# A change to a kernel

A Trainium2 kernel in raw Bass. Each change is traced through the code before it is run; then its result is given, and at the end why.

## The inputs

From the reference program:

~~~python
D_MODEL = 1024
BATCH = 1
SEQ = 512
DEPTH = 2
N_EVEN = (DEPTH + 1) // 2
N_ODD = DEPTH // 2
DN_ALPHA = (2 * DEPTH) ** 0.25
DN_BETA = (8 * DEPTH) ** -0.25
LN_EPS = 1e-5
RWKV_WIDTH = D_MODEL // 2
RWKV_HEAD_DIM = 64
RWKV_HEADS = RWKV_WIDTH // RWKV_HEAD_DIM
W_LORA = 64
A_LORA = 64
G_LORA = 128
RWKV_GN_EPS = 64e-5
RWKV_COLS = 3 * RWKV_WIDTH + W_LORA + A_LORA + G_LORA
RWKV_SPLITS = [RWKV_WIDTH, 2 * RWKV_WIDTH, 3 * RWKV_WIDTH, 3 * RWKV_WIDTH + W_LORA, 3 * RWKV_WIDTH + W_LORA + A_LORA]
LRU_WIDTH = D_MODEL // 2
LRU_BLOCKS = 8
LRU_BLOCK = LRU_WIDTH // LRU_BLOCKS
LRU_C = 8.0
LRU_CONV = 4
EVEN_IN = RWKV_COLS + 2 * LRU_WIDTH
EVEN_MIX = RWKV_WIDTH + LRU_WIDTH
CONF_WIDTH = D_MODEL // 2
CONF_CONV = 31
SSM_INNER = D_MODEL
SSM_HEAD_DIM = 64
SSM_HEADS = SSM_INNER // SSM_HEAD_DIM
SSM_GROUPS = 2
SSM_HEADS_PER_GROUP = SSM_HEADS // SSM_GROUPS
SSM_STATE = 128
SSM_CONV = 4
SSM_CHUNK = 128
SSM_XBC = SSM_INNER + 2 * SSM_GROUPS * SSM_STATE
N_MEM = 256
~~~

The reference program's inputs, by name, type and shape:

~~~text
x: float32 [1, 512, 1024]
mem: float32 [1, 256, 1024]
ev_w_in: float32 [1, 1024, 2816]
ev_mu: float32 [1, 1792]
ev_w0: float32 [1, 512]
ev_w2: float32 [1, 64, 512]
ev_a0: float32 [1, 512]
ev_a2: float32 [1, 64, 512]
ev_g2: float32 [1, 128, 512]
ev_k_k: float32 [1, 512]
ev_k_a: float32 [1, 512]
ev_r_k: float32 [1, 8, 64]
ev_gn_g: float32 [1, 512]
ev_gn_b: float32 [1, 512]
ev_lru_conv_w: float32 [1, 4, 512]
ev_lru_conv_b: float32 [1, 512]
ev_lru_wa: float32 [1, 8, 64, 64]
ev_lru_ba: float32 [1, 512]
ev_lru_wx: float32 [1, 8, 64, 64]
ev_lru_bx: float32 [1, 512]
ev_lru_lam: float32 [1, 512]
ev_w_out: float32 [1, 1024, 1024]
od_w_in: float32 [1, 1024, 3600]
od_cf_conv_w: float32 [1, 31, 512]
od_cf_conv_b: float32 [1, 512]
od_cf_ln_g: float32 [1, 512]
od_cf_ln_b: float32 [1, 512]
od_ssm_conv_w: float32 [1, 4, 1536]
od_ssm_conv_b: float32 [1, 1536]
od_dt_bias: float32 [1, 16]
od_a_log: float32 [1, 16]
od_d_skip: float32 [1, 16]
od_ssm_norm_g: float32 [1, 1024]
od_w_out: float32 [1, 1536, 1024]
xa_wq: float32 [2, 1024, 1024]
xa_wk: float32 [2, 1024, 1024]
xa_wv: float32 [2, 1024, 1024]
xa_wo: float32 [2, 1024, 1024]
ffn_w1: float32 [2, 1024, 4096]
ffn_w2: float32 [2, 4096, 1024]
ln_mix_g: float32 [2, 1024]
ln_mix_b: float32 [2, 1024]
ln_mem_g: float32 [2, 1024]
ln_mem_b: float32 [2, 1024]
ln_ffn_g: float32 [2, 1024]
ln_ffn_b: float32 [2, 1024]
~~~

## The kernel

This version passes the check below. Parts that the changes do not touch are left out, as marked.

~~~python
from collections import deque
from contextlib import ExitStack
import concourse.bass as bass
from concourse import mybir
F32 = mybir.dt.float32
F32R = mybir.dt.float32r
ALU = mybir.AluOpType
ACT = mybir.ActivationFunctionType
AX_X = mybir.AxisListType.X
P = 128
T = 512
D = 1024
KD = D // P
NT = T // P
MEM = 256
HALF = 512
CHUNK = 1024
W_SLOTS = 3
PAD = 4
PW = PAD + T
ALPHA = 4.0 ** 0.25
# ... lines 22 to 25 left out
QUARTERS = 4
# ... lines 27 to 29 left out
SC = 128
NSC = T // SC
CONF_TAPS = 31
POOL_TAPS = 14
DVE_TAPS = CONF_TAPS - POOL_TAPS - 1
CP = 32
# ... lines 36 to 39 left out
PLACE1 = [(("cgate", "cval")[_i % 2], _i // 2) for _i in range(8)] + [("dtin", 0)] + [("xbc", _i) for _i in range(12)] + \
# ... lines 41 to 48 left out
FIRST = {}
_n = 0
for _name, _count in STREAM:
    FIRST[_name] = _n
# ... lines 53 to 58 stand in the diff
             ("ccw", CONF_TAPS * 4), ("ccb", 4), ("clg", 4), ("clb", 4),
             ("scw", 48), ("scb", 12), ("sng", 8), ("dsk", 8), ("lng", 48), ("lnb", 48), ("dtb", 1), ("alog", 1)]
VEC = {}
_n = 0
for _name, _count in VEC_TILES:
# ... lines 64 to 66 left out
TILES = []
for _l in range(2):
    if _l == 0:
# ... lines 70 to 74 left out
            TILES += [(f"rz0_{_v}", 2 if _v < 5 else 1), (f"rz1_{_v}", 2 if _v < 5 else 1)]
        TILES += [("rgt0", 2), ("rtw0", 2), ("rgt1", 2), ("rtw1", 2), ("rg", 4), ("rat0", 2), ("rrho0", 2), ("rat1", 2),
                  ("rrho1", 2)]
        TILES += [("rst", 4), ("ro", 4)]
# ... lines 79 to 95 stand in the diff
    for _q in range(QUARTERS):
        TILES += [(f"up{_l}_{_q}", 8), (f"down{_l}_{_q}", 8)]
    if _l == 0:
        TILES += [("lnt0_2", 8)]
BANK = {}
AFTER = {}
TILE_OWNER = []
_made = {}
# ... lines 104 to 111 stand in the diff
        BANK[_name, _i] = _b
# ... lines 113 to 122 stand in the diff
    _kind = _name.rstrip("0123456789_")
    FAMILY[_name] = _kind
    BEFORE.setdefault(_name, _seen.get(_kind, 0))
# ... lines 126 to 135 stand in the diff
    if FAMILY[_name] in GROUP:
        _n += 1
        MADE[GROUP[FAMILY[_name]]].append(_n)
def build(nc, x_tok, x_feat, mem_feat, weights, vectors, lora, lru_w, ln_rows, out):
    with ExitStack() as ctx:
        base = (nc.sbuf_base + 31) // 32 * 32
        place = {"at": base}
        def sb(name, shape, dt=F32, at=None):
            size = 4
            for n in shape[1:]:
                size *= n
            if at is None:
                at = place["at"]
                place["at"] = at + (size + 31) // 32 * 32
            return nc.alloc_sbuf_tensor_at(name, shape, dt, offset=at)
# ... lines 151 to 156 left out
        act_hi = sb("act_hi", [P, 12, T], F32R)
        act_lo = sb("act_lo", [P, 12, T], F32R)
        aux_at = place["at"]
# ... lines 160 to 170 left out
        ident = sb("ident", [P, P])
        ones = sb("ones", [P, P])
# ... lines 173 to 182 left out
        identr = sb("identr", [P, P], F32R, at=eye2_at)
        causal = sb("causal", [P, NSC, SC], at=eye2_at + P * 4)
        causalr = sb("causalr", [P, T], F32R, at=eye2_at + P * 4)
        m_scan = sb("m_scan", [P, T])
        small = sb("small", [P, 256])
        lnst = sb("lnst", [P, NT, 12])
        lnmv = sb("lnmv", [P, NT, 2])
# ... lines 190 to 195 stand in the diff
        lru_at = place["at"]
        lru_sb = sb("lru_sb", [P, 8, P])
        p0 = sb("p0", [P, 22, PW], at=aux_at)
# ... lines 199 to 205 left out
        NBT = [pair("nbt0", h_at, 0), pair("nbt1", h_at, 1)]
# ... lines 207 to 220 left out
        SLOT0 = [2, 3, 0, 1, 4, 5, 6, 7]
# ... lines 222 to 239 left out
        p1 = sb("p1", [P, 29, PW], at=aux_at)
        after_p1 = (aux_at + 29 * PW * 4 + 31) // 32 * 32
        cu = sb("cu", [P, 4, CP + T], at=after_p1)
        cacc = sb("cacc", [P, 4, T], at=after_p1 + 4 * (CP + T) * 4)
        cacc2 = sb("cacc2", [P, 2, T], at=gb_at + 4096)
        sconv = sb("sconv", [P, 2, T], at=after_p1 + 4 * (CP + T) * 4 + 8192)
        cprod = sb("cprod", [P, 2, T], at=lru_at)
        sdt = sb("sdt", [16, 2, T], at=lora_at)
# ... lines 248 to 255 stand in the diff
        xdtd = sb("xdtd", [P, 2, HALF], at=h_at + 12288)
        bt = sb("bt", [P, NSC, 256], at=gb_at)
        cbt = sb("cbt", [P, 2, T], at=gb_at + 4096)
        csq = sb("csq", [P, 4, T], at=after_p1)
        mts = sb("mts", [P, 4, T], at=after_p1)
        spill = nc.dram_tensor("spill", [P, NT, D], F32).ap()
        stm = sb("stm", [P, 4, NSC, 16])
        def mt(n):
            return mts[:, n % 4]
        def xdt(c):
# ... lines 266 to 272 stand in the diff
        def S(name):
            if name not in sems:
                sems[name] = ctx.enter_context(nc.semaphore(name))
            return sems[name]
# ... lines 277 to 279 left out
        def bank(stg, i):
            return ps[BANK[stg, i]]
        def of(stg, suffix, n):
            return S(FAMILY[stg] + suffix), BEFORE[stg] + n
        def made(kind, n):
            return S("mixer_mm"), MADE[kind][n - 1]
# ... lines 286 to 294 left out
        def _(sp):
# ... lines 296 to 305 left out
            for c in range(2, N_CHUNKS):
                if c >= W_SLOTS:
                    sp.wait_ge(S("w_split"), c - W_SLOTS + 1)
                sp.dma_start(w_raw[:, c % W_SLOTS], weights[SOURCE[c]]).then_inc(landed[c % W_SLOTS], 16)
# ... lines 310 to 312 left out
                if c in ln_at:
# ... lines 314 to 318 left out
                    sp.dma_start(gb[:], ln_rows[n:n + 1].to_broadcast([P, 2, D])).then_inc(S("gb_in"), 16)
# ... lines 320 to 336 left out
        def _(pool):
# ... lines 338 to 353 left out
            pool.tensor_scalar(center[:], bdones[:], -1.0 / RD, None, ALU.mult).then_inc(S("pool_step"), 1)
            fill.n += 1
            pool.wait_ge(S("pool_step"), fill.n)
            pool.tensor_tensor(center[:], center[:], ident[:], ALU.add).then_inc(S("pool_step"), 1)
# ... lines 358 to 390 left out
            pool.memset(small[:, 250:251], GN_EPS).then_inc(S("masks"), 1)
# ... lines 392 to 411 left out
            pool.wait_ge(*made("rprod", 10))
            clear(yt_(0, 2), 0)
            pool.wait_ge(*made("rprod", 20))
            clear(yt_(1, 2), 0)
            for j in range(4):
                pool.wait_ge(S("lru_out"), 2 * j + 2)
                pool.tensor_tensor(lc[:, j], lc[:, j], li[:, j], ALU.mult).then_inc(S("l_gx"), 1)
                if j in (1, 2):
                    for b in range(2):
                        pool.wait_ge(*made("rz", 4 * j - 2 + 2 * b))
                        clear(yt_(b, j + 2), 0)
            for b in range(2):
                pool.wait_ge(*made("ryt", 9 + b))
# ... lines 425 to 429 left out
            fill(m_scan[:].rearrange("p (c t) -> p c t", t=SC)[:, :, 0:1], 0.0)
            fill(causal[:], 0.0)
            sel(causal[:], ALU.is_ge, 0, [[0, NSC], [1, SC]], -1, -1e30)
# ... lines 433 to 440 stand in the diff
                    pool.tensor_tensor(cacc2[:, j % 2], cacc2[:, j % 2], cprod[:, added % 2], ALU.add)\
                        .then_inc(S("c_add"), 1)
                    pool.wait_ge(S("c_add"), added)
            pool.wait_ge(S("h_out"), 16)
            pool.wait_ge(S("s_dtee"), 1)
            for n in range(6):
                c, q = divmod(n, 2)
                pool.wait_ge(S("sxt_out"), n + 1)
                if n >= 2:
                    pool.wait_ge(*made("sst", n - 1))
                cols = slice(q * 512, q * 512 + 512)
                pool.tensor_tensor(xdtd[:, q].rearrange("p (h v) -> p h v", v=64),
                                   xdt(c)[:, cols].rearrange("p (h v) -> p h v", v=64),
                                   bc(stm[:, 2, c, 8 * q:8 * q + 8], 64), ALU.mult).then_inc(S("s_xdtd"), 1)
        @block.tensor
        def _(pe):
            def take(stg, i):
                if AFTER[stg, i]:
                    pe.wait_ge(*out_sem(*AFTER[stg, i]))
                return bank(stg, i)
            def mm3(o, whi, wlo, xhi, xlo, first, last):
# ... lines 462 to 468 stand in the diff
                    s = c % W_SLOTS
                    if k == 0:
                        banks[i] = take(*place[i]) if place else take(stg, i)
                        pe.wait_ge(S("w_split"), c + 1)
                    cols = slice(k * P, k * P + P)
                    last = mm3(banks[i][:, 0:n], w_hi[:, s, cols], w_lo[:, s, cols], xhi[:, k, 0:n], xlo[:, k, 0:n],
                               k == 0, k == KD - 1)
                    if k == KD - 1:
                        last.then_inc(S("chunk_done"), 1)
                first = 0
                if ready:
                    for k in range(KD + 1):
                        if k < KD:
                            pe.wait_ge(*ready(k))
                            piece(0, k)
                        if k:
                            piece(1, k - 1)
                    first = 2
                for i in range(first, count):
                    if i in between:
# ... lines 489 to 494 stand in the diff
                    o = [take(stg, half * tiles + t) for t in range(tiles)]
                    c0 = FIRST[stg] + half * n_half
                    def product(k, t):
                        s, kk = (c0 + k // 2) % W_SLOTS, k % 2
                        cols = slice(kk * HALF, kk * HALF + HALF)
# ... lines 500 to 503 left out
                    for i in range(n_half - together):
                        pe.wait_ge(S("w_split"), c0 + i + 1)
                        for k in (2 * i, 2 * i + 1):
                            if between and half == 0 and k in between:
                                between[k]()
                            if ready and half == 0:
                                pe.wait_ge(*ready(k))
# ... lines 511 to 514 left out
                    for t in range(tiles):
                        for k in range(kts - 2 * together, kts):
                            if ready and half == 0 and t == 0:
                                pe.wait_ge(*ready(k))
# ... lines 519 to 530 left out
            def low_rank(b):
                if b:
                    pe.wait_ge(S("r_ops"), 1)
                else:
                    pe.wait_ge(S("r_lora"), 2)
                    pe.wait_ge(S("masks"), 1)
# ... lines 537 to 720 left out
            def even_back():
                pe.wait_ge(S("ro_out"), 2 * NT)
                for jj in range(4):
# ... lines 724 to 726 left out
                    last.then_inc(S("mixer_mm"), 1)
            def lru():
                pe.wait_ge(S("l_conv"), 4)
                for j in range(4):
                    for m in range(2):
                        o = take("lru", 2 * j + m)
                        pe.matmul(o[:], lru_sb[:, 4 * m + j], lc[:, j], start=True, stop=True)\
                            .then_inc(S("mixer_mm"), 1)
            def even_mixer():
                def project(n):
                    feature_major(IN0[n][0], IN0[n][1], act_hi, act_lo, T,
                                  ready=(lambda k: (S("x_split"), k // 2 + 1)) if n == 0 else None)
# ... lines 739 to 760 left out
                for b in range(2):
                    pe.wait_ge(*out_sem(f"rz{b}_5", 1))
                    transitions(b, 0)
                even_output()
                for b in range(2):
                    transitions(b, 1)
                scan()
# ... lines 768 to 794 stand in the diff
            def dt_tokens():
                pe.wait_ge(S("s_acum"), 1)
                for m in range(2):
# ... lines 798 to 800 left out
                    last.then_inc(S("mixer_mm"), 1)
            def dt_last():
                o = take("slast", 0)
                pe.wait_ge(*out_sem("stok", 2))
                pe.matmul(o[:, 0:64], lastrow[:], stm[:, 1].rearrange("p c h -> p (c h)"), start=True, stop=True)\
                    .then_inc(S("mixer_mm"), 1)
            def values_to_tokens(c):
                pe.wait_ge(S("s_conv"), 8)
                for q in range(2):
                    o = take("sxt", 2 * c + q)
                    for j in range(4):
                        last = pe.transpose(o[:, j * P:j * P + P],
                                            p1[:, XS + 4 * q + j, PAD + c * SC:PAD + c * SC + SC], ident[:])
                    last.then_inc(S("mixer_mm"), 1)
            def keys_to_tokens():
                pe.wait_ge(S("s_conv"), 12)
                for q in range(2):
# ... lines 818 to 823 left out
                    last.then_inc(S("mixer_mm"), 1)
                for g in range(2):
                    o = take("scb", g)
                    for c in range(NSC):
                        cols = slice(PAD + c * SC, PAD + c * SC + SC)
                        last = pe.matmul(o[:, c * SC:c * SC + SC], p1[:, BS + g, cols], p1[:, CS + g, cols],
                                         start=True, stop=True)
                    last.then_inc(S("mixer_mm"), 1)
            def chunk_states(c):
                pe.wait_ge(*out_sem("sbt", c // 2 + 1))
                for g in range(2):
                    pe.wait_ge(S("s_xdtd"), 2 * c + g + 1)
                    o = take("sst", 2 * c + g)
                    pe.matmul(o[:], bt[:, c, g * P:g * P + P], xdtd[:, g], start=True, stop=True)\
                        .then_inc(S("mixer_mm"), 1)
            def from_states(c):
                for g in range(2):
                    pe.wait_ge(*out_sem("sst", 2 * c - 2 + g + 1))
                    o = take("yoff", 2 * c - 2 + g)
                    pe.matmul(o[:], p1[:, CS + g, PAD + c * SC:PAD + c * SC + SC], prev[:, c - 1, g * HALF:g * HALF + HALF],
                              start=True, stop=True).then_inc(S("mixer_mm"), 1)
            def channel_mean():
                o = take("cmean", 0)
                for j in range(4):
# ... lines 848 to 875 stand in the diff
                        pe.wait_ge(S("s_mt"), hd + 1)
                        for c in range(NSC):
                            rows = slice(64 * q, 64 * q + 64)
                            cols = slice(c * SC, c * SC + SC)
                            pe.matmul(o[rows, cols], xdt(c)[:, hd * 64:hd * 64 + 64], mt(hd)[:, cols],
                                      start=(c == 0), stop=False, skip_group_check=True)
                    pe.wait_ge(S("yoff_out"), 4 + hp // 4 + 1)
                    for c in range(1, NSC):
# ... lines 884 to 891 stand in the diff
                n = 3 * l + which
                for t in range(NT):
                    if t < NT - 1:
# ... lines 895 to 902 left out
            def attention(l):
# ... lines 904 to 912 left out
                for hp in range(2):
                    for t in range(NT):
                        o = take(f"s{l}", 4 * hp + t)
                        tok = slice(t * P, t * P + P)
                        for q in range(2):
                            hd = 2 * hp + q
# ... lines 919 to 946 left out
            def mlp(l):
                for q in range(QUARTERS):
                    feature_major(f"up{l}_{q}", 8, act_hi, act_lo, T,
                                  ready=(lambda k: of(f"lnt{l}_1", "_out", k + 1)) if q == 0 else None)
                    token_major(f"down{l}_{q}", NT, KD, aux_hi, aux_lo,
                                ready=lambda k, q=q: of(f"up{l}_{q}", "_lo", k + 1), by_token=q == QUARTERS - 1)
            for l in range(2):
                if l == 0:
# ... lines 955 to 969 stand in the diff
                if l == 0:
                    to_features(0, 2)
        @block.scalar
        def _(act):
            n_split = [0]
            n_step = [0]
            def step(ins):
                n_step[0] += 1
                ins.then_inc(S("act_step"), 1)
                act.wait_ge(S("act_step"), n_step[0])
            counts = {"in_out": 14}
            def done(ins, name):
                counts[name] = counts.get(name, 0) + 1
                ins.then_inc(S(name), 1)
                act.wait_ge(S(name), counts[name])
            def split(upto):
                while n_split[0] < min(upto, N_CHUNKS):
                    c = n_split[0]
                    s = c % W_SLOTS
                    act.wait_ge(landed[s], 16 * (c // W_SLOTS + 1))
                    if c >= W_SLOTS:
                        act.wait_ge(S("chunk_done"), c - W_SLOTS + 1)
                    act.activation(w_hi[:, s], w_raw[:, s], ACT.Copy).then_inc(S("w_hi_done"), 1)
                    n_split[0] += 1
# ... lines 994 to 1008 left out
            def gates(b):
                if b:
                    act.wait_ge(S("r_ops"), 1)
                for j in range(2):
                    act.wait_ge(*made("rlora", 4 * b + j + 1))
# ... lines 1014 to 1244 left out
            def conf_product(n):
                j, k = divmod(n, POOL_TAPS)
                src = cu[:, j, CP - (CONF_TAPS - 1) + k:CP - (CONF_TAPS - 1) + k + T]
                added = (POOL_TAPS - 1) * j + k
                if k == 0:
                    act.wait_ge(S("cval_out"), j + 1)
# ... lines 1251 to 1257 left out
            def conf_first(j):
                act.wait_ge(S("cval_out"), j + 1)
                act.wait_ge(*out_sem(*AFTER["cacc", j]))
                at = CP - (CONF_TAPS - 1) + POOL_TAPS
                done(act.activation(bank("cacc", j)[:], cu[:, j, at:at + T], ACT.Identity, bias=V("ccb", j),
                                    scale=V("ccw", 4 * POOL_TAPS + j)), "c_first")
            def ssd_first(m):
                if m >= 2:
# ... lines 1266 to 1271 stand in the diff
            for i in range(29):
                chunk("in1", i)
                stg, n = PLACE1[i]
                if stg == "cgate":
                    done(act.activation(p1[:, 4 + n, PAD:PW], bank(stg, n)[:], ACT.Sigmoid), "cgate_out")
                elif stg == "dtin":
                    done(act.activation(p1[0:16, DT, PAD:PW], bank(stg, n)[0:16], ACT.Identity,
                                        bias=vec[0:16, VEC["dtb"]:VEC["dtb"] + 1]), "dtin_out")
# ... lines 1280 to 1290 left out
                if i == 8:
                    raw = p1[0:16, DT, PAD:PW]
                    step(act.activation(sdt[:, 0], raw, ACT.Abs))
# ... lines 1294 to 1375 stand in the diff
                if i == 7:
                    memory(1)
            attention(1)
            mlp(1)
        @block.vector
        def _(dve):
            n_split = [0]
            n_step = [0]
            def step(ins, lag=0):
                n_step[0] += 1
                ins.then_inc(S("dve_step"), 1)
                if n_step[0] > lag:
                    dve.wait_ge(S("dve_step"), n_step[0] - lag)
            counts = {}
            def done(ins, name):
                counts[name] = counts.get(name, 0) + 1
                ins.then_inc(S(name), 1)
                dve.wait_ge(S(name), counts[name])
            def f(ap):
                return ap.bitcast(F32)
            def split(upto):
                while n_split[0] < min(upto, N_CHUNKS):
                    c = n_split[0]
                    s = c % W_SLOTS
                    dve.wait_ge(S("w_hi_done"), c + 1)
                    dve.tensor_tensor(w_lo[:, s], w_raw[:, s], f(w_hi[:, s]), ALU.subtract).then_inc(S("w_split"), 1)
                    n_split[0] += 1
# ... lines 1403 to 1408 left out
            def tt(o, a, b_, op):
                return dve.tensor_tensor(o, a, b_, op)
            def stt(o, a, s, b_, op0, op1):
                return dve.scalar_tensor_tensor(out=o, in0=a, scalar=s, in1=b_, op0=op0, op1=op1)
            MUL, ADD, SUB = ALU.mult, ALU.add, ALU.subtract
# ... lines 1414 to 1422 left out
            def scaled_keys(b):
                for j in range(2):
                    ins = dve.tensor_scalar(NBT[b][:, j], p0[:, 4 + 2 * b + j, PAD:PW], V("kk", 2 * b + j), None, MUL)
# ... lines 1426 to 1805 left out
            def conf_sum(j):
                dve.wait_ge(S("c_add"), (POOL_TAPS - 1) * (j + 1))
                done(tt(cacc[:, j], bank("cacc", j)[:], cacc2[:, j % 2], ADD), "cacc_out")
            def ssd_conv(m):
                x_, d_ = bank("xbc", m), sconv[:, m % 2]
                dve.wait_ge(S("s_first"), m + 1)
                for k in range(1, 4):
                    ins = stt(d_[:, k:T], x_[:, 0:T - k], V("scw", 12 * (3 - k) + m), d_[:, k:T], MUL, ADD)
                    if k < 3:
                        step(ins)
# ... lines 1816 to 1823 stand in the diff
                for q in range(2):
                    dve.wait_ge(*made("sxt", 2 * c + q + 1))
                    done(tt(by_head(xdt(c)[:, q * HALF:q * HALF + HALF]), by_head(bank("sxt", 2 * c + q)[:]),
                            bc(stm[:, 0, c, 8 * q:8 * q + 8], 64), MUL), "sxt_out")
            def next_state(c):
                for g in range(2):
                    dve.wait_ge(*out_sem("sst", 2 * c - 2 + g + 1))
                    cols = slice(g * HALF, g * HALF + HALF)
                    nxt = by_head(prev[:, c, cols])
                    step(tt(nxt, by_head(prev[:, c - 1, cols]), bc(stm[:, 3, c, 8 * g:8 * g + 8], 64), MUL))
                    dve.wait_ge(*made("sst", 2 * c + g + 1))
                    done(tt(nxt, nxt, by_head(bank("sst", 2 * c + g)[:]), ADD), "sst_out")
            def grown(c):
                dve.wait_ge(S("h_out"), 16)
                for g in range(2):
                    dve.wait_ge(*made("yoff", 2 * c - 2 + g + 1))
# ... lines 1840 to 1843 left out
            for i in range(29):
# ... lines 1845 to 1848 left out
                if 2 <= i < 10 and i % 2 == 0:
                    j = i // 2 - 1
                    dve.wait_ge(S("cgate_out"), j + 1)
                    dve.wait_ge(S("chunk_done"), FIRST["in1"] + i)
                    done(tt(cu[:, j, CP:CP + T], bank("cval", j)[:], p1[:, 4 + j, PAD:PW], MUL), "cval_out")
                if 10 <= i < 22:
# ... lines 1855 to 1904 stand in the diff
                    done(tt(mt(n), mt(n), cbt[:, hp // 4], MUL), "s_mt")
            def rstd(g):
                dve.wait_ge(S("rsum_out"), g + 1)
                root = small[:, RROOT + 4 * g:RROOT + 4 * g + 4]
                done(dve.reciprocal(root, root), "r_rstd")
            def rms(g):
                dve.wait_ge(*made("rbc", g + 1))
                for j in range(4):
                    z_ = p1[:, ZS + 4 * g + j, PAD:PW]
                    done(stt(z_, z_, V("sng", 4 * g + j), bank(f"rbc{g}", 0)[:], MUL, MUL), "mix_f1")
# ... lines 1915 to 1923 stand in the diff
                dve.wait_ge(*made("sy", hp + 1))
                xs, z_ = p1[:, XS + hp, PAD:PW], p1[:, ZS + hp, PAD:PW]
                done(stt(xs, xs, V("dsk", hp), bank(f"sy{hp}", 0)[:], MUL, ADD), "sy_out")
                dve.wait_ge(S("zin_out"), hp + 1)
# ... lines 1928 to 1941 stand in the diff
            for half in range(2):
                for i in range(6):
                    (chunk if i < 5 else ahead)("out1", 6 * half + i)
# ... lines 1945 to 1952 left out
def kernel(**inputs):
# ... lines 1954 to 1983 left out
    def tiles(v):
        v = v.reshape(-1, v.shape[-1])
        return v.reshape(v.shape[0] * v.shape[1] // P, P).T
# ... lines 1987 to 1997 left out
    lru = _np.zeros((P, 8, P), _np.float32)
# ... lines 1999 to 2021 left out
~~~

## The check

Each version is built for the chip and then run in the instruction-level simulator with its race detector on. The run must end, and the outputs must be finite and agree with the reference within bounds. A version can fail by a data race, a semaphore race, a deadlock, NaN or inf, wrong values, a read of memory that it has not written, or a refusal by the build. The simulator fills memory that was never written with NaN and refuses most reads of bytes that still belong to an earlier tile.

## Change 1, to the kernel above

~~~diff
--- before.py
+++ after.py
@@ -53,6 +53,9 @@
     _n += _count
 N_CHUNKS = _n
 SOURCE = list(range(N_CHUNKS))
+for _half in range(2):
+    _at = FIRST["out1"] + 6 * _half
+    SOURCE[_at:_at + 6] = [_at + _i for _i in (2, 3, 0, 1, 4, 5)]
 SOURCE[FIRST["in1"]:FIRST["in1"] + 8] = [FIRST["in1"] + _i for _i in (4, 0, 5, 1, 6, 2, 7, 3)]
 VEC_TILES = [("mu", 14), ("w0", 4), ("a0", 4), ("kk", 4), ("ka", 4), ("rk", 4), ("gng", 4), ("gnb", 4),
              ("lcw", 16), ("lcb", 4), ("lba", 4), ("lbx", 4), ("lam", 4),
@@ -79,17 +82,17 @@
         TILES += [("out0", 4), ("rback", 4), ("out0", 4)]
     else:
         INSERTED = {2: [("cacc", 1)], 5: [("cacc", 1)], 8: [("cacc", 1)], 14: [("cacc", 1)],
-                    12: [("free cacc", 0)], 13: [("stok", 2)], 16: [("free cacc", 1)], 18: [("slast", 1)],
+                    12: [("free cacc", 0)], 15: [("stok", 2)], 16: [("free cacc", 1)], 18: [("slast", 1)],
                     20: [("sxt", 2)], 21: [("free cacc", 2), ("sxt", 2)], 22: [("sxt", 2)], 23: [("sxt", 2)],
-                    24: [("sbt", 2), ("scb", 2)], 25: [("free cacc", 3), ("sst", 2), ("cmean", 1)],
-                    26: [("sst", 2), ("yoff", 2)], 27: [("sst", 2), ("csum", 1)], 28: [("yoff", 2), ("crb", 1), ("sbc0", 2)]}
+                    24: [("sbt", 2), ("scb", 2)], 25: [("sst", 2)], 26: [("free cacc", 3), ("sst", 2), ("cmean", 1), ("yoff", 2)],
+                    27: [("sst", 2)], 28: [("yoff", 2)]}
         for _i in range(29):
             TILES += INSERTED.get(_i, []) + [(PLACE1[_i][0], 1)]
-        TILES += [("yoff", 2)]
+        TILES += [("csum", 1), ("yoff", 2), ("sbc0", 2), ("sbc1", 2)]
         for _h in range(8):
-            TILES += [(f"sbc{_h + 1}", 2)] * (_h < 7) + [(f"sy{_h}", 1)]
-            TILES += [("rsum0", 1)] * (_h == 4) + [("rbc0", 1)] * (_h == 6)
-        TILES += [("out1", 4), ("rsum1", 1), ("rbc1", 1), ("out1", 4)]
+            TILES += [(f"sbc{_h + 2}", 2)] * (_h < 6) + [(f"sy{_h}", 1)]
+            TILES += [("crb", 1)] * (_h == 0) + [("rsum", 1)] * (_h == 1) + [("rbc0", 1)] * (_h == 6)
+        TILES += [("out1", 4), ("rbc1", 1), ("free rsum", 0), ("out1", 4)]
     TILES += [(f"k{_l}", 8), (f"lnt{_l}_0", 8), (f"v{_l}", 4), (f"q{_l}", 8), (f"s{_l}", 8),
               (f"pt{_l}_0", 4), (f"pt{_l}_1", 4), (f"pv{_l}_0", 4), (f"pv{_l}_1", 4), (f"wo{_l}", 8),
               (f"lnt{_l}_1", 8)]
@@ -104,8 +107,8 @@
 _free = deque(range(8))
 _last = [None] * 8
 for _name, _count in TILES:
-    if _name == "free cacc":
-        _free.append(BANK["cacc", _count])
+    if _name in ("free cacc", "free rsum"):
+        _free.append(BANK[_name[5:], _count])
         continue
     for _i in range(_made.get(_name, 0), _made.get(_name, 0) + _count):
         _b = _free.popleft()
@@ -113,10 +116,10 @@
         AFTER[_name, _i] = _last[_b]
         _last[_b] = (_name, _i + 1)
         TILE_OWNER.append((_name, _i + 1))
-        if _name != "cacc":
+        if _name not in ("cacc", "rsum"):
             _free.append(_b)
     _made[_name] = _made.get(_name, 0) + _count
-TILES = [_tile for _tile in TILES if _tile[0] != "free cacc"]
+TILES = [_tile for _tile in TILES if _tile[0] not in ("free cacc", "free rsum")]
 FAMILY, BEFORE = {}, {}
 _seen = {}
 for _name, _count in TILES:
@@ -126,10 +129,10 @@
     _seen[_kind] = _seen.get(_kind, 0) + _count
 GROUP = {"rdec": "rlora", "ra": "rlora", "rg": "rlora", "rgt": "rt", "rtw": "rt", "rat": "rt", "rrho": "rt",
          "cmean": "c", "csum": "c", "crb": "c"}
-for _name in "rss rbon rprod rtok rw lru ryt rz rback stok slast sxt sbt scb sst yoff sbc sy rsum rbc".split():
+for _name in "rss rbon rprod rtok rw lru ryt rz rback stok slast sxt sbt scb sst yoff sbc sy rbc".split():
     GROUP[_name] = _name
 RELEASED = {("rst", 1): 3, ("rst", 2): 4, ("rst", 3): 7, ("rst", 4): 7,
-            ("ro", 1): 3, ("ro", 2): 4, ("ro", 3): 7, ("ro", 4): 8}
+            ("rsum", 1): 2, ("ro", 1): 3, ("ro", 2): 4, ("ro", 3): 7, ("ro", 4): 8}
 MADE = {_kind: [] for _kind in GROUP.values()}
 _n = 0
 for _name, _i in TILE_OWNER:
@@ -190,6 +193,7 @@
         lnsd = sb("lnsd", [P, NT])
         eps = sb("eps", [P, 1])
         omu = sb("omu", [P, 14])
+        heads16 = sb("heads16", [P, 16])
         dend = sb("dend", [P, 2, 2, NRC])
         lora_at = place["at"]
         lora_sb = sb("lora_sb", [P, 2, T])
@@ -248,8 +252,10 @@
         DT, XS, BS, CS, ZS = 8, 9, 17, 19, 21
         YT1 = [0, 1, 2, 3] + [ZS + i for i in range(8)]
         prev = sb("prev", [P, NSC - 1, D], at=aux_at)
-        acum_hi = sb("acum_hi", [16, T], F32R, at=aux_at + 12288)
-        acum_lo = sb("acum_lo", [16, T], F32R, at=aux_at + 14336)
+        from_sums = sb("from_sums", [48, T], at=aux_at + 12288)
+        to_sums = sb("to_sums", [48, T], at=aux_at + 14336)
+        head_sums = [sb("head_sums01", [48, 2, T], at=after_p1 + 4 * (CP + T) * 4 + 8192), sb("head_sums23", [48, 2, T], at=lru_at)]
+        SLOT1 = [4, 5, 6, 7, 0, 1, 2, 3, 8, 9, 10, 11]
         assert 16384 <= 8 * PW * 4
         xdts = [sb("xdt01", [P, 2, D], at=act_at + 16384), sb("xdt23", [P, 2, D], at=act_at + 40960)]
         yoff = sb("yoff", [P, NSC - 1, D], at=h_at)
@@ -266,7 +272,7 @@
             return xdts[c // 2][:, c % 2]
         def done_of(r, c):
             return small[:, r + 16 * c:r + 16 * c + 16]
-        GROWTH, NEGATED, CROOT, RROOT = 0, 64, 202, 206
+        GROWTH, CROOT, RROOT = 0, 202, 206
         assert place["at"] <= nc.sbuf_usable_end and after_p1 + 20992 <= mix_end
         ps = [ctx.enter_context(nc.psum_tensor(f"bank{i}", [P, 512], F32)) for i in range(8)]
         sems = {}
@@ -433,8 +439,15 @@
             pool.tensor_copy(causalr[:], causal[:].rearrange("p c t -> p (c t)")).then_inc(S("pool_step"), 1)
             fill.n += 1
             pool.wait_ge(S("pool_step"), fill.n)
+            pool.tensor_tensor(heads16[:], ident[:, 0:16], ident[:, 32:48], ALU.add).then_inc(S("pool_step"), 1)
+            fill.n += 1
+            pool.wait_ge(S("pool_step"), fill.n)
             pool.tensor_copy(identr[:], ident[:]).then_inc(S("masks"), 1)
             for j in range(4):
+                if j == 2:
+                    pool.wait_ge(S("cval_out"), 4)
+                    pool.memset(to_sums[:], -1.0).then_inc(S("sums_set"), 1)
+                    pool.memset(from_sums[:], 1.0).then_inc(S("sums_set"), 1)
                 for n in range(1, POOL_TAPS):
                     added = (POOL_TAPS - 1) * j + n
                     pool.wait_ge(S("c_prod"), POOL_TAPS * j + n + 1)
@@ -462,7 +475,7 @@
                 pe.matmul(o, whi, xlo, start=first, stop=False)
                 pe.matmul(o, wlo, xhi, start=False, stop=False)
                 return pe.matmul(o, whi, xhi, start=False, stop=last)
-            def feature_major(stg, count, xhi, xlo, n, ready=None, between={}, place=None):
+            def feature_major(stg, count, xhi, xlo, n, ready=None, between={}, inside={}, place=None):
                 banks = {}
                 def piece(i, k):
                     c = FIRST[stg] + i
@@ -489,6 +502,8 @@
                         between[i]()
                     for k in range(KD):
                         piece(i, k)
+                        if i in inside:
+                            inside[i](k)
             def token_major(stg, tiles, kts, xhi, xlo, ready=None, between=None, by_token=False, slot=range(12)):
                 n_half = kts // 2
                 for half in range(2):
@@ -768,27 +783,34 @@
             def decay_rows(hp):
                 for q in range(2):
                     hd = 2 * hp + q
+                    pe.wait_ge(S("s_head"), hd + 1)
                     o = take(f"sbc{hp}", q)
-                    head = identr[0:16, hd:hd + 1].to_broadcast([16, P])
-                    pe.matmul(o[:], head, acum_hi[:], start=True, stop=False)
-                    pe.matmul(o[:], head, acum_lo[:], start=False, stop=False)
-                    pe.matmul(o[:], identr[:], causalr[:], start=False, stop=True).then_inc(S("mixer_mm"), 1)
-            def token_sums(name, tiles):
-                o = take(name, 0)
+                    to_head = head_sums[hp % 2]
+                    for c in range(NSC):
+                        cols = slice(c * SC, c * SC + SC)
+                        pe.matmul(o[:, cols], from_sums[:, cols], to_head[:, q, cols], start=(c == 0), stop=False,
+                                  skip_group_check=True)
+                    pe.matmul(o[:], identr[:], causalr[:], start=False, stop=True, skip_group_check=True)\
+                        .then_inc(S("mixer_mm"), 1)
+            def token_sums(o, tile, j, first):
                 for c in range(NSC):
-                    for j in range(4):
-                        last = pe.matmul(o[:, c:c + 1], tiles(j)[:, c * SC:c * SC + SC], ones[:, 0:1], start=(j == 0),
-                                         stop=(j == 3))
-                last.then_inc(S("mixer_mm"), 1)
+                    last = pe.matmul(o[:, c:c + 1], tile[:, c * SC:c * SC + SC], ones[:, 0:1],
+                                     start=(first and c == 0), stop=(j == 3), skip_group_check=True)
+                return last
+            def square_sums(hp):
+                g, j = divmod(hp, 4)
+                if hp == 0:
+                    take("rsum", 0)
+                pe.wait_ge(S("s_ysq"), hp + 1)
+                last = token_sums(bank("rsum", 0)[:, 4 * g:4 * g + 4], p1[:, XS + hp, PAD:PW], j, hp == 0)
+                if j == 3:
+                    last.then_inc(S("rsum_mm"), 1)
             def across_features(name, at):
                 o = take(name, 0)
                 for c in range(NSC):
                     last = pe.matmul(o[:, c * SC:c * SC + SC], small[:, at + c:at + c + 1].to_broadcast([P, P]), ident[:],
                                      start=True, stop=True)
                 last.then_inc(S("mixer_mm"), 1)
-            def square_sums(g):
-                pe.wait_ge(S("s_ysq"), 4 * g + 4)
-                token_sums(f"rsum{g}", lambda j: p1[:, XS + 4 * g + j, PAD:PW])
             def square_roots(g):
                 pe.wait_ge(S("r_rstd"), g + 1)
                 across_features(f"rbc{g}", RROOT + 4 * g)
@@ -848,28 +870,26 @@
                     pe.wait_ge(S("cacc_out"), j + 1)
                     last = pe.matmul(o[:], ones[:], cacc[:, j], start=(j == 0), stop=(j == 3))
                 last.then_inc(S("mixer_mm"), 1)
-            def at_25():
-                chunk_states(0)
-                channel_mean()
             def at_26():
                 chunk_states(1)
+                channel_mean()
                 from_states(1)
-            def at_27():
-                chunk_states(2)
-                pe.wait_ge(S("c_sq"), 4)
-                token_sums("csum", lambda j: csq[:, j])
-            def at_28():
-                from_states(2)
-                pe.wait_ge(S("c_rstd"), 1)
-                across_features("crb", CROOT)
-                pe.wait_ge(S("s_alo"), 1)
+            def variance(k):
+                if k % 2:
+                    if k == 1:
+                        take("csum", 0)
+                    pe.wait_ge(S("c_sq"), k // 2 + 1)
+                    last = token_sums(bank("csum", 0), csq[:, k // 2], k // 2, k == 1)
+                    if k == KD - 1:
+                        last.then_inc(S("mixer_mm"), 1)
+            def odd_mixer():
+                from_states(3)
                 pe.wait_ge(S("masks"), 2)
                 decay_rows(0)
-            def odd_mixer():
-                from_states(3)
+                decay_rows(1)
                 for hp in range(8):
-                    if hp < 7:
-                        decay_rows(hp + 1)
+                    if hp < 6:
+                        decay_rows(hp + 2)
                     o = take(f"sy{hp}", 0)
                     for q in range(2):
                         hd = 2 * hp + q
@@ -884,8 +904,11 @@
                         last = pe.matmul(o[:, c * SC:c * SC + SC], yoff[:, c - 1, hp * P:hp * P + P], ident[:],
                                          start=False, stop=(c == NSC - 1), skip_group_check=True)
                     last.then_inc(S("mixer_mm"), 1)
-                    if hp == 4:
-                        square_sums(0)
+                    if hp == 0:
+                        pe.wait_ge(S("c_rstd"), 1)
+                        across_features("crb", CROOT)
+                    if hp:
+                        square_sums(hp - 1)
                     if hp == 6:
                         square_roots(0)
             def to_features(l, which):
@@ -955,15 +978,16 @@
                     even_mixer()
                 else:
                     feature_major("in1", 29, act_hi, act_lo, T, ready=lambda k: of("lnt0_2", "_out", k + 1),
-                                  between={13: dt_tokens, 18: dt_last, 20: lambda: values_to_tokens(0),
+                                  between={15: dt_tokens, 18: dt_last, 20: lambda: values_to_tokens(0),
                                            21: lambda: values_to_tokens(1), 22: lambda: values_to_tokens(2),
-                                           23: lambda: values_to_tokens(3), 24: keys_to_tokens, 25: at_25, 26: at_26,
-                                           27: at_27, 28: at_28}, place=PLACE1)
+                                           23: lambda: values_to_tokens(3), 24: keys_to_tokens, 25: lambda: chunk_states(0),
+                                           26: at_26, 27: lambda: chunk_states(2), 28: lambda: from_states(2)},
+                                  inside={28: variance}, place=PLACE1)
                     odd_mixer()
                 token_major(f"out{l}", NT, 8 if l == 0 else 12, act_hi, act_lo,
                             ready=lambda k, l=l: (S("mix_lo"), 8 * l + k + 1),
-                            between={2: lambda: square_sums(1), 4: lambda: square_roots(1)} if l else {3: even_back},
-                            slot=range(12) if l else SLOT0)
+                            between={1: lambda: square_sums(7), 5: lambda: square_roots(1)} if l else {3: even_back},
+                            slot=SLOT1 if l else SLOT0)
                 attention(l)
                 to_features(l, 1)
                 mlp(l)
@@ -1266,6 +1290,15 @@
                     act.wait_ge(S("s_conv"), m - 1)
                 done(act.activation(sconv[:, m % 2], bank("xbc", m)[:], ACT.Identity, bias=V("scb", m),
                                     scale=V("scw", 36 + m)), "s_first")
+            def head_row(hp):
+                if hp >= 2:
+                    act.wait_ge(*made("sbc", 2 * hp - 2))
+                else:
+                    act.wait_ge(S("masks"), 2)
+                for q in range(2):
+                    hd = 2 * hp + q
+                    done(act.activation(head_sums[hp % 2][:, q], to_sums[:], ACT.Copy, scale=heads16[0:48, hd:hd + 1]),
+                         "s_head")
             def ssd_gate(m):
                 act.wait_ge(S("xbc_out"), m + 1)
                 done(act.activation(p1[:, XS + m, PAD:PW], sconv[:, m % 2], ACT.Silu), "s_conv")
@@ -1294,82 +1327,84 @@
                     step(act.activation(sdt[:, 0], sdt[:, 0], ACT.Exp, scale=-1.0))
                     step(act.activation(small[0:16, 200:201], vec[0:16, VEC["alog"]:VEC["alog"] + 1], ACT.Exp))
                     done(act.activation(sdt[:, 0], sdt[:, 0], ACT.Ln, bias=1.0), "s_sp")
-                if i == 11:
+                if i == 14:
+                    act.wait_ge(S("sums_set"), 2)
                     act.wait_ge(S("s_acum"), 1)
-                    done(act.activation(acum_hi[:], sdt[:, 1], ACT.Copy), "s_ahi")
+                    step(act.activation(to_sums[0:16], sdt[:, 1], ACT.Copy))
+                    done(act.activation(from_sums[32:48], sdt[:, 1], ACT.Copy), "s_sums")
                 if 10 <= i < 22:
                     ssd_gate(i - 10)
                 if i == 17:
                     act.wait_ge(*made("slast", 1))
                     done(act.activation(stm[:, 3], bank("slast", 0)[:, 0:64].rearrange("p (c h) -> p c h", c=NSC),
                                         ACT.Copy), "slast_out")
-                if i == 19:
-                    tokens = stm[:, 1].rearrange("p c h -> p (c h)")
+                if i == 22:
                     act.wait_ge(S("s_dte"), 1)
                     step(act.activation(stm[:, 2], stm[:, 2], ACT.Exp))
                     step(act.activation(stm[:, 3], stm[:, 3], ACT.Exp))
-                    step(act.activation(small[:, GROWTH:GROWTH + 64], tokens, ACT.Exp))
-                    done(act.activation(small[:, NEGATED:NEGATED + 64], tokens, ACT.Copy, scale=-1.0), "s_dtee")
+                    done(act.activation(small[:, GROWTH:GROWTH + 64], stm[:, 1].rearrange("p c h -> p (c h)"), ACT.Exp),
+                         "s_dtee")
                 if i == 23:
                     for q in range(2):
                         act.wait_ge(*made("sbt", q + 1))
                         done(act.activation(bt[:, 2 * q:2 * q + 2].rearrange("p c n -> p (c n)"), bank("sbt", q)[:],
                                             ACT.Copy), "sbt_out")
+                if i == 24:
                     act.wait_ge(S("cacc_out"), 4)
                     for g in range(2):
                         act.wait_ge(*made("scb", g + 1))
                         done(act.activation(cbt[:, g], bank("scb", g)[:], ACT.Copy), "scb_out")
-                if i == 24:
                     for g in range(2):
                         act.wait_ge(*made("sst", g + 1))
                         done(act.activation(prev[:, 0, g * HALF:g * HALF + HALF], bank("sst", g)[:], ACT.Copy), "sst_out")
-                if i == 25:
+                if i == 26:
                     for j in range(4):
                         act.wait_ge(S("c_cent"), j + 1)
                         done(act.activation(csq[:, j], cacc[:, j], ACT.Square), "c_sq")
-                if i == 26:
-                    act.wait_ge(*made("c", 2))
-                    done(act.activation(small[:, CROOT:CROOT + 4], bank("csum", 0)[:, 0:4], ACT.Sqrt, bias=eps[:, 0:1],
-                                        scale=1.0 / 512), "csum_out")
+                if i == 27:
+                    head_row(0)
+                    head_row(1)
             split(FIRST["out1"] + W_SLOTS)
             def decays(hp):
                 for n in (2 * hp, 2 * hp + 1):
                     act.wait_ge(*made("sbc", n + 1))
                     if hp >= 2:
                         act.wait_ge(*made("sy", hp - 1))
-                    for c in range(NSC):
-                        cols = slice(c * SC, c * SC + SC)
-                        at = NEGATED + 16 * c + n
-                        ins = act.activation(mt(n)[:, cols], bank(f"sbc{hp}", n % 2)[:, cols], ACT.Exp,
-                                             bias=small[:, at:at + 1])
-                        if c == NSC - 1:
-                            done(ins, "sbc_out")
+                    done(act.activation(mt(n), bank(f"sbc{hp}", n % 2)[:], ACT.Exp), "sbc_out")
             def mix_hi(first, last):
                 for i in range(first, last):
                     act.wait_ge(S("mix_f1"), i - 3)
                     done(act.activation(act_hi[:, i], p1[:, YT1[i], PAD:PW], ACT.Copy), "mix_hi")
             def root(g):
-                act.wait_ge(*made("rsum", g + 1))
+                act.wait_ge(S("rsum_mm"), g + 1)
                 at = RROOT + 4 * g
-                done(act.activation(small[:, at:at + 4], bank(f"rsum{g}", 0)[:, 0:4], ACT.Sqrt, bias=eps[:, 0:1],
+                done(act.activation(small[:, at:at + 4], bank("rsum", 0)[:, 4 * g:4 * g + 4], ACT.Sqrt, bias=eps[:, 0:1],
                                     scale=1.0 / 512), "rsum_out")
             act.wait_ge(*made("c", 2))
-            decays(0)
-            decays(1)
-            for j in range(4):
+            done(act.activation(small[:, CROOT:CROOT + 4], bank("csum", 0)[:, 0:4], ACT.Sqrt, bias=eps[:, 0:1],
+                                scale=1.0 / 512), "csum_out")
+            for hp in range(2):
+                decays(hp)
+                head_row(hp + 2)
+            def conf_gate(j):
                 act.wait_ge(S("crb_out"), 1)
                 step(act.activation(cacc[:, j], cacc[:, j], ACT.Silu, bias=V("clb", j), scale=V("clg", j)))
-                done(act.activation(act_hi[:, j], cacc[:, j], ACT.Copy), "mix_hi")
+                done(act.activation(act_hi[:, j], cacc[:, j], ACT.Copy), "conf_hi")
             for hp in range(8):
                 if hp < 6:
                     decays(hp + 2)
+                if hp < 4:
+                    head_row(hp + 4)
                 act.wait_ge(S("s_y"), hp + 1)
                 done(act.activation(p1[:, XS + hp, PAD:PW], p1[:, ZS + hp, PAD:PW], ACT.Square), "s_ysq")
                 if hp == 5:
                     root(0)
+                if hp >= 5:
+                    conf_gate(hp - 5)
             mix_hi(4, 8)
             split(FIRST["out1"] + 1 + W_SLOTS)
             root(1)
+            conf_gate(3)
             mix_hi(8, 12)
             for i in range(12):
                 (chunk if i < 11 else ahead)("out1", i)
@@ -1816,8 +1851,8 @@
                     else:
                         done(ins, "xbc_out")
             def taps_by(i):
-                at = [0, 0, 0, 3, 8, 13, 18, 23, 28, 33]
-                return at[i] if i < 10 else min(33 + 2 * (i - 9) if i < 22 else 57 + 5 * (i - 21), 4 * DVE_TAPS)
+                at = [0, 0, 0, 3, 8, 13, 18, 23, 28, 31]
+                return at[i] if i < 10 else min(31 + 2 * (i - 9) if i < 22 else 55 + 4 * (i - 21), 4 * DVE_TAPS)
             def by_head(ap):
                 return ap.rearrange("p (h v) -> p h v", v=64)
             def values(c):
@@ -1855,50 +1890,41 @@
                     ssd_conv(i - 10)
                 if i:
                     conf_taps(taps_by(i - 1), taps_by(i))
-                if i in (10, 14, 19, 23):
-                    conf_sum((10, 14, 19, 23).index(i))
-                if i == 10:
+                if i in (10, 14, 20, 24):
+                    conf_sum((10, 14, 20, 24).index(i))
+                if i == 9:
                     dve.wait_ge(S("s_sp"), 1)
                     dve.wait_ge(S("masks"), 2)
                     raw = p1[0:16, DT, PAD:PW]
                     step(stt(sdt[:, 0], raw, 0.0, sdt[:, 0], ALU.max, ADD))
                     step(dve.tensor_scalar(raw, sdt[:, 0], small[0:16, 200:201], -1.0, MUL, MUL))
                     done(dve.tensor_tensor_scan(sdt[:, 1], m_scan[0:16], raw, 0.0, MUL, ADD), "s_acum")
-                if i == 13:
-                    dve.wait_ge(S("s_ahi"), 1)
-                    done(tt(acum_lo[:], sdt[:, 1], f(acum_hi[:]), SUB), "s_alo")
-                if i == 14:
+                if i == 15:
                     for m in range(2):
                         dve.wait_ge(*made("stok", m + 1))
                         done(dve.tensor_copy(stm[:, m].rearrange("p c h -> p (c h)"), bank("stok", m)[:, 0:64]),
                              "stok_out")
-                if i == 19:
+                if i == 18:
                     dve.wait_ge(S("slast_out"), 1)
                     done(tt(stm[:, 2], stm[:, 3], stm[:, 1], SUB), "s_dte")
                 if 20 <= i < 24:
                     values(i - 20)
-                if i == 25:
+                if i == 26:
                     dve.wait_ge(*made("c", 1))
                     for j in range(4):
                         ins = stt(cacc[:, j], bank("cmean", 0)[:], -1.0 / 512, cacc[:, j], MUL, ADD)
                         done(ins, "c_cent")
                     done(dve.tensor_copy(small[:, 255:256], small[:, 254:255]), "cmean_out")
-                if i == 26:
                     next_state(1)
                     grown(1)
                 if i == 27:
-                    dve.wait_ge(S("csum_out"), 1)
-                    root = small[:, CROOT:CROOT + 4]
-                    done(dve.reciprocal(root, root), "c_rstd")
                     next_state(2)
                 if i == 28:
                     grown(2)
-                    dve.wait_ge(*made("c", 3))
-                    for j in range(4):
-                        step(tt(cacc[:, j], cacc[:, j], bank("crb", 0)[:], MUL))
-                    done(dve.tensor_copy(small[:, 255:256], small[:, 254:255]), "crb_out")
             split(FIRST["out1"] + W_SLOTS)
             grown(3)
+            dve.wait_ge(S("csum_out"), 1)
+            done(dve.reciprocal(small[:, CROOT:CROOT + 4], small[:, CROOT:CROOT + 4]), "c_rstd")
             def scores(hp):
                 for n in (2 * hp, 2 * hp + 1):
                     dve.wait_ge(S("sbc_out"), n + 1)
@@ -1915,9 +1941,17 @@
                 done(dve.tensor_copy(small[:, 255:256], small[:, 254:255]), "rbc_out")
             def mix_lo(first, last):
                 for i in range(first, last):
-                    dve.wait_ge(S("mix_hi"), 8 + i + 1)
-                    src = cacc[:, i] if i < 4 else p1[:, YT1[i], PAD:PW]
-                    done(tt(act_lo[:, i], src, f(act_hi[:, i]), SUB), "mix_lo")
+                    dve.wait_ge(S("mix_hi"), 8 + i - 3)
+                    done(tt(act_lo[:, i], p1[:, YT1[i], PAD:PW], f(act_hi[:, i]), SUB), "mix_lo")
+            def conf_lo(j):
+                dve.wait_ge(S("conf_hi"), j + 1)
+                done(tt(act_lo[:, j], cacc[:, j], f(act_hi[:, j]), SUB), "mix_lo")
+            def conf_norm(first, last):
+                dve.wait_ge(*made("c", 3))
+                for j in range(first, last):
+                    step(tt(cacc[:, j], cacc[:, j], bank("crb", 0)[:], MUL))
+                if last == 4:
+                    done(dve.tensor_copy(small[:, 255:256], small[:, 254:255]), "crb_out")
             scores(0)
             scores(1)
             for hp in range(8):
@@ -1928,14 +1962,18 @@
                 done(tt(z_, xs, z_, MUL), "s_y")
                 if hp < 6:
                     scores(hp + 2)
-                if 1 <= hp < 5:
-                    mix_lo(hp - 1, hp)
-                if hp == 6:
+                if hp in (1, 2):
+                    conf_norm(2 * hp - 2, 2 * hp)
+                if hp == 5:
                     rstd(0)
             rms(0)
             mix_lo(4, 8)
+            conf_lo(0)
+            conf_lo(1)
+            conf_lo(2)
             split(FIRST["out1"] + 1 + W_SLOTS)
             rstd(1)
+            conf_lo(3)
             rms(1)
             mix_lo(8, 12)
             done(dve.tensor_copy(small[:, 255:256], small[:, 254:255]), "mix_done")
~~~

### Trace

**Step 1. Inventory, in diff order.**
- `SOURCE` for `out1` is permuted by chunk (2, 3, 0, 1, 4, 5) in each half.
- `INSERTED` and `TILES` change: `stok` at 15, `cmean` at 26, `csum` after tile 28, `sbc0` and `sbc1` before the head loop, `crb` after `sy0`, one held `rsum` after `sy1`.
- `free rsum`, `GROUP` and `RELEASED` change: `rsum` leaves `mixer_mm` and is released at `rsum_out` 2.
- New SBUF: `heads16`, `from_sums`, `to_sums`, `head_sums`. `acum_hi`, `acum_lo` and `NEGATED` go.
- Pool gets the `heads16` add and two memsets (`sums_set`).
- PE: an `inside` hook, new `decay_rows`, `token_sums`, `square_sums`, `variance`, and another order in `odd_mixer`.
- ACT: `head_row`, one Exp per head in `decays`, `conf_gate` late, moved copies.
- DVE: taps, `conf_sum`, `conf_norm`, `conf_lo` and `s_acum` move.

**Step 2. Is the `out1` permutation consistent?** Each chunk holds two k tiles. Source chunks 2, 3 are features 4..7 and 0, 1 are features 0..3. `SLOT1` begins 4, 5, 6, 7, 0, 1, 2, 3. The `mix_lo` increments come as `mix_lo(4, 8)`, `conf_lo(0..3)`, `mix_lo(8, 12)`, the same order. `(S("mix_lo"), 8 * l + k + 1)` therefore matches.

**Step 3. Decay values.** `to_sums` rows 0..15 are acum and the rest -1. `from_sums` rows 32..47 are acum and the rest 1. `heads16` has a one at rows hd and 32+hd. The product is acum[t] - acum[s], then the mask is added. For c=0 `start` clears the bank's bits, c=1..3 overwrite their own columns, and the mask matmul adds everywhere. Exp without the old bias gives the same function. K=48 starts at partition 0, and the ACT write to `[32:48]` starts on a quadrant.

**Step 4. Who owns the new bytes?** `from_sums` and `to_sums` cover aux_at+12288..16384, p1 slots 5..7 (2064 bytes each). `prev` ends at 12288, and DT (slot 8) starts at 16512. The slots' last reader is the `cval` multiply, and the memsets follow `pool.wait_ge(S("cval_out"), 4)`. ACT overwrites parts after `sums_set` 2. `head_sums01` (4096 bytes) lies on `sconv`, whose last reader is ACT's gate 11 at i=21; `head_row(0)` runs at 27. `head_sums23` lies on `cprod`; Pool's reads end before `cacc_out` 4, which ACT waits for at i=24.

**Step 5. Is `head_sums` reused too early?** `head_row(2)` waits for `made("sbc", 2)`, the end of `decay_rows(0)`, the reader of that buffer. `head_row(hp)` waits for 2hp-2 in general; for hp=7 it is 12, the end of `decay_rows(5)`. PE waits for `s_head` hd+1, and ACT waited for its `from_sums` write before. `heads16` is complete before the second `masks` increment.

**Step 6. Taps.** `DVE_TAPS` is 16. `taps_by(10)`=33, `taps_by(14)`=41, `taps_by(20)`=53, `taps_by(24)`=min(67, 64)=64. The sums need 16, 32, 48, 64, all met. The banks are freed at 12, 16, 21, 26, after sums at 10, 14, 20, 24. `cbt` overwrites `cacc2` only after `cacc_out` 4. ACT at i=14 waits for Pool, which needs 28 products of `conf_product`; the lines that schedule them are left out.

**Step 7. Banks at 25..28.** With `cacc` 3 held, `sst` 0 takes the bank of `sxt` 7 (DVE i=23). At 26, `cmean` takes the bank of `scb` 1, released by ACT at i=24, and `yoff` 1 takes that of `sst` 0. At 27, tile 27 waits for `sst_out` 3, which DVE gives at i=26. At 28, `piece(28, 0)` takes its tile before `variance(1)` takes `csum`, matching the list. `csum` reads `csq` with `c_sq` from ACT i=26. No cycle appears.

**Step 8. Head loop.** `sbc2` tile 1 takes the `csum` bank, and `csum_out` precedes `decays(0)` on ACT. `crb` waits for `c_rstd`, which DVE does after `grown(3)`, before `scores(0)`. `sbc5` tile 0 takes the `crb` bank at hp=3 and needs `crb_out`, done by DVE at hp=2; that needs only `sy2` and `sbc4`. ACT's `decays(hp + 2)` needs `sy` of the current hp, which PE makes from scores already issued. `square_sums(hp - 1)` needs the square from ACT's previous trip. `csq` shares bytes with `mts`, but `made("c", 2)` precedes `decays(0)`.

**Step 9. Output projection.** At k=1 `square_sums(7)` finds `s_ysq` 8. Chunk 0 completes from `mix_lo` 9 and 10, so ACT and DVE pass their splits for chunk 3. `root(1)`, `rstd(1)` follow, and k=5 `square_roots(1)` gets `r_rstd` 2. k=7 needs `conf_lo(3)`, which follows `conf_gate(3)`. `rms(1)` needs `rbc1` from k=5. No cycle. `act_hi` slots 0..3 end before `xdt01` (byte 16384), and the `csum` wait covers the last `in1` reads.

**Step 10. Shared `rsum` bank.** The single `start` at hp=0, c=0 clears the bits; columns 1..7 overwrite once and then add. The sums are right. `root(0)` reads columns 0:4 after `rsum_mm` 1, while `square_sums(5)`, released by `s_ysq` 6, may write columns 4:8. Nothing orders them. The Trainium skill's PSUM page says that different addresses in one bank and quadrant still collide on the chip. The bytes are disjoint, so an address-based detector sees nothing; a bank-based one would report it. The `RELEASED` entries for `ro` show two outputs drained from one bank in the base too, but their ordering lines are left out, so this does not close.

**Step 11. Operand legality.** `ACT.Copy` with a `[48, 1]` scale is new among the printed lines. The ScalarE page allows scale as a per-partition pointer; the skill does not say whether the builder restricts Copy.

**Step 12. Weighing.** Values, slots, aliases and waits agree in the printed lines. The riskiest new overlap is the `from_sums`/`to_sums` region, closed by `pool.wait_ge(S("cval_out"), 4)`. The open point is the `rsum` bank read beside a PE write to other columns. If the detector counts banks, a race is met first there. On byte overlap the version is expected to pass, and that is the more likely outcome.

Verdict before the run: it passes the check (chance of passing: 62 in 100).

### Result

The version failed with a data race.

~~~text
PsumBankConflict: PSUM bank conflict (core 0): Activation READ(bank5) and the earlier PE WRITE(bank5) both use PSUM bank 5, partitions 0-31, and nothing orders them: the earlier instruction is PE instruction #6158 and engine Activation is only synchronized with PE instructions through #6139.
Prior Instruction I-7985 :  PE Matmult out=[dt.float32@bank5_set+7:[[512, 128], [1, 1]]] in=[dt.float32@ones_65_set:[[128, 128], [1, 1]], dt.float32@p1_114_set+7612:[[14964, 128], [1, 128]]] start_tensor_calc=False stop_tensor_calc=False tile_size=(128, 128) tile_position=(0, 0) 
Current Instruction I-13021 : ACT Activation wait:S[rsum_mm]>=1 out=[dt.float32@small_78_set+206:[[256, 128], [1, 4]]] in=[dt.float32@bank5_set:[[512, 128], [1, 4]], dt.float32@eps_82_set:[[1, 128], [1, 1]], 0.001953125, 0] func=ActivationFunctionType.Sqrt  update:S[rsum_out]++1
~~~

## Trying a fix

Step 10 found this: `bank5` is the shared `rsum` bank. Offset +7612 in `p1_114_set` is slot 14, so the PE write is `square_sums(5)`; the read is `root(0)`. `square_sums(4)` is equally exposed, so the wait for `rsum_out` 1 belongs before it.

~~~diff
--- before.py
+++ after.py
@@ -802,4 +802,6 @@
                 if hp == 0:
                     take("rsum", 0)
+                elif hp == 4:
+                    pe.wait_ge(S("rsum_out"), 1)
                 pe.wait_ge(S("s_ysq"), hp + 1)
                 last = token_sums(bank("rsum", 0)[:, 4 * g:4 * g + 4], p1[:, XS + hp, PAD:PW], j, hp == 0)
~~~

Every write to columns 4:8 now follows the read by `root(0)`. That read needs `sy5`, `sbc7` and `rsum_mm` 1, all issued by PE before `square_sums(4)`, so no cycle appears. The second `rsum_out` increment follows `rsum_mm` 2 and hence the new wait. The remaining risk is a second fault in the output projection, which the first run may not have reached and whose `token_major` lines are partly left out. Chance of passing: 77 in 100.

The patched version passed the check.

The patched version passed, which confirms that the missing order was the fault; it was not run on a chip. The wait cures the fault and keeps the held bank and the early sums. It gives up an overlap: `square_sums(4)` and the PE work behind it, `sy6` included, now follow `root(0)`, hence ACT's square of hp=5.

## Why change 1 failed

The deciding rule is in the message and on the Trainium skill's PSUM page: two engines on one bank and quadrant need an order, whatever the columns. Before the change `rsum0` and `rsum1` were separate tiles. All sums of a group were issued together, the read waited for their end, and PE took the second tile through `take`, which waits for the bank's earlier owner. That page has measured TensorE writes against ScalarE reads at disjoint columns raising `PSUM_COLLISION`, with colliding reads mostly returning wrong data. A chip would be harmed whenever the two overlap in time.

The trace in hindsight. Step 10 found the pair, `root(0)` against `square_sums(5)` after `s_ysq` 6, and stated that nothing orders them. It left open whether the detector goes by addresses or by banks. The check's text does not say which, but the skill page that step 10 cited says to guard by bank and quadrant, so the unordered pair was the stronger ground for a verdict.

The false step is step 12, which leaned on byte overlap and called a pass "the more likely outcome"; nothing printed supported that assumption. Step 10 also left out `square_sums(4)`, which the try added: released by `s_ysq` 5 and issued after `sy5`, it was equally unordered with `root(0)`.

To carry over. When a change puts two accumulation groups into one held PSUM bank, check that every access by ScalarE or VectorE to either group is ordered against every matmul, of either group, that writes the same bank and quadrant; disjoint columns do not separate them.
